# A change to a kernel

A Trainium2 kernel in Tile. Each change is traced through the code before it is run; then its result is given, and at the end why.

## The inputs

From the reference program:

~~~python
D_MODEL = 1024
BATCH = 1
SEQ = 2048
DEPTH = 1
CHUNK = 64
HEAD_DIM = 64
D_RWKV = 512
D_ATT = 512
D_MIX = D_RWKV + D_ATT
N_RWKV_HEADS = D_RWKV // HEAD_DIM
N_ATT_HEADS = D_ATT // HEAD_DIM
LORA_W = 64
LORA_A = 64
N_LEFT_CHUNKS = 8
BAND = (N_LEFT_CHUNKS + 1) * CHUNK
REL_CLIP = 128
N_REL = CHUNK + REL_CLIP
RMS_EPS = 1e-6
GN_EPS = 64e-5
D_SHIFT = 4 * D_RWKV + LORA_W + LORA_A
D_IN = D_SHIFT + 4 * D_ATT
kernel_name = 'hybrid_rwkv7_chunkattn_adaln_trunk'
_drawn_inputs = setup_inputs
def setup_inputs(seed: int = 0) -> dict:
    key = jax.random.key(seed)
    ks = jax.random.split(key, 22)
    n = lambda i, shape: jax.random.normal(ks[i], shape, jnp.float32)
    L = DEPTH
    return {
        'x': n(0, (BATCH, SEQ, D_MODEL)),
        'c': n(1, (BATCH, D_MODEL)),
        'norm_g': 1.0 + 0.1 * n(2, (L, D_MODEL)),
        'w_ada': n(3, (L, D_MODEL, 3 * D_MODEL)) * (0.5 * D_MODEL ** -0.5),
        'b_ada': 0.02 * n(4, (L, 3 * D_MODEL)),
        'w_in': n(5, (L, D_MODEL, D_IN)) * (D_MODEL ** -0.5),
        'mu_shift': jax.random.uniform(ks[6], (L, D_SHIFT), jnp.float32),
        'w0': -1.0 + 0.5 * n(7, (L, D_RWKV)),
        'w2': n(8, (L, LORA_W, D_RWKV)) * (0.5 * LORA_W ** -0.5),
        'a0': 0.5 * n(9, (L, D_RWKV)),
        'a2': n(10, (L, LORA_A, D_RWKV)) * (0.5 * LORA_A ** -0.5),
        'k_k': 0.85 + 0.05 * n(11, (L, D_RWKV)),
        'k_a': 1.0 + 0.05 * n(12, (L, D_RWKV)),
        'r_k': 0.1 * n(13, (L, N_RWKV_HEADS, HEAD_DIM)),
        'lnx_g': 1.0 + 0.1 * n(14, (L, D_RWKV)),
        'lnx_b': 0.02 * n(15, (L, D_RWKV)),
        'q_norm_g': 1.0 + 0.1 * n(16, (L, HEAD_DIM)),
        'k_norm_g': 1.0 + 0.1 * n(17, (L, HEAD_DIM)),
        'rel_bias': 0.5 * n(18, (L, N_ATT_HEADS, N_REL)),
        'w_out': n(19, (L, D_MIX, D_MODEL)) * (D_MIX ** -0.5),
    }
def setup_inputs(seed=0):
    import zlib
    import numpy as np
    out = dict(_drawn_inputs(seed))
    spreads = {}
    factors = {'b_ada': 4.614,
     'w2': 5.488,
     'k_k': 40.344,
     'k_a': 7.012,
     'lnx_g': 5.127,
     'lnx_b': 27.27,
     'q_norm_g': 8.0,
     'k_norm_g': 8.0,
     'rel_bias': 8.0}
    for name, (base, spread) in spreads.items():
        noise = np.random.default_rng([zlib.crc32(name.encode()), seed]).standard_normal(out[name].shape)
        drawn = base * np.exp(spread * noise) if base else spread * noise
        out[name] = jnp.asarray(drawn.astype(out[name].dtype))
    for name, factor in factors.items():
        out[name] = (out[name] * factor).astype(out[name].dtype)
    return out
~~~

## The kernel

This version passes the check below. Parts that the changes do not touch are left out, as marked.

~~~python
import math
from contextlib import ExitStack, nullcontext
import numpy as np
import concourse.bass as bass
import concourse.tile as tile
from concourse import mybir
F32 = mybir.dt.float32
F32R = mybir.dt.float32r
BF16 = mybir.dt.bfloat16
AF = mybir.ActivationFunctionType
ALU = mybir.AluOpType
AX = mybir.AxisListType
PSUM = bass.MemoryType.PSUM
DRAM = bass.MemoryType.DRAM
P = 128
TCARGS = dict(schedule_with_timeline_sim=True)
S = 2048
D = 1024
KT = D // P
NP = 4
TA = 512
TR = 256
NCB = TR // 64
C0 = math.exp(-0.5)
BIG = 1e30
SC = {}
# ... lines 27 to 31 left out
NSC = _o
F0, F1, NPRE = 0, 0.95, 1
CS = {}
# ... lines 35 to 38 left out
NCS = _o
NCP = CS["ma"][0]
# ... lines 41 to 54 left out
def body(tc, nc, x, xT, wi, wadaT, wo, sc, cst, bx, w2, a2, cb, eyes, outT):
    ctx = ExitStack()
    with ctx:
        pool = lambda name, st=ctx, **k: st.enter_context(tc.tile_pool(name=name, **k))
# ... lines 59 to 62 left out
        y_d = dp.tile([NP, P, S], F32, name="y_d")
        ar_d = dp.tile([NP, P, 2 * S], F32, name="ar_d")
        kb_d = dp.tile([NP, P, 2 * S], F32, name="kb_d")
        bv_d = dp.tile([NP, P, S], F32, name="bv_d")
        v_d = dp.tile([NP, P, S], F32, name="v_d")
        sg_d = dp.tile([NP, P, S], F32, name="sg_d")
        sct = cp.tile([P, NSC], F32, name="sct")
        nc.sync.dma_start(out=sct, in_=sc)
        cs = cp.tile([P, NCP], F32, name="cs")
# ... lines 72 to 74 left out
        C = lambda n: cs[:, CS[n][0]:CS[n][1]]
        ident = C("ident")
        dv = cp.tile([P, 44], F32, name="dv")
        _d = [0]
        def derived(w):
            o = _d[0]
            _d[0] += w
            return dv[:, o:o + w]
        nhalf = cp.tile([P, 16], F32, name="nhalf")
        nc.gpsimd.memset(nhalf, -0.5)
        def sub(eng, out, full, hi):
            eng.tensor_tensor(out=out, in0=full, in1=hi.bitcast(F32), op=ALU.subtract)
        def split_half(src, q):
            raw = wx.tile([P, 512], F32, name="raw", tag="raw", bufs=3)
            nc.sync.dma_start(out=raw, in_=src[:, q * 512:(q + 1) * 512])
            hi = wx.tile([P, 512], F32R, name="whi", tag="whi", bufs=3)
            nc.scalar.copy(out=hi, in_=raw)
            lo = wx.tile([P, 512], F32R, name="wlo", tag="wlo", bufs=3)
            sub(nc.gpsimd, lo, raw, hi)
            return hi, lo
        def gemm_k(ps, w, h, k, kw, first, last):
            (wh, wl), (hh, hl) = w, h
            f = slice(kw * P, kw * P + P)
            nc.tensor.matmul(ps, lhsT=wh[:, f], rhs=hh[:, k, :], start=first, stop=False)
            nc.tensor.matmul(ps, lhsT=wh[:, f], rhs=hl[:, k, :], start=False, stop=False)
            nc.tensor.matmul(ps, lhsT=wl[:, f], rhs=hh[:, k, :], start=False, stop=last)
        def gemm(ps, src, h):
            ws = [split_half(src, q) for q in range(2)]
            for k in range(KT):
                gemm_k(ps, ws[k // 4], h, k, k % 4, k == 0, k == KT - 1)
        modv = cp.tile([P, 24], F32, name="modv")
        wcall = cp.tile([P, NP, S // 64], F32, name="wcall")
        def mod_part(wp, sil, ms):
            for m in ms:
                w = wp.tile([P, D], F32, name="wada", bufs=7)
                nc.sync.dma_start(out=w, in_=wadaT[m])
                nc.vector.tensor_tensor_reduce(out=w, in0=w, in1=sil, scale=1.0, scalar=0.0, op0=ALU.mult, op1=ALU.add,
                                               accum_out=modv[:, m:m + 1])
                nc.vector.tensor_tensor(out=modv[:, m:m + 1], in0=modv[:, m:m + 1], in1=col("bada", m), op=ALU.add)
# ... lines 114 to 116 left out
def q_setup(tc, nc, e):
    eyes, pool, dp, C, ar_d, kb_d, y_d = (e[k] for k in ("eyes", "pool", "dp", "C", "ar_d", "kb_d", "y_d"))
    wo, xT, outT, psp, modv, split_half, gemm_k, sub = (e[k] for k in ("wo", "xT", "outT", "psp", "modv", "split_half", "gemm_k", "sub"))
    xa_d = dp.tile([KT, P, S], F32, name="xa_d")
    rq = pool("rq", e["ctx"], bufs=1, side="right")
    NB = S // TR
    l_d = dp.tile([NB, NCB * 2 * 8, 32, 32], F32, name="l_d")
    xt_d = dp.tile([NB, NCB * 2 * 8, 32, 32], F32, name="xt_d")
    blk_st = {}
    pace = [None]
    def load2(name, src, b):
        o = rq.tile([P, NP, NCB, 2, 64], F32, name=name, bufs=2)
        nc.sync.dma_start(out=o.rearrange("p k a b c -> p k (a b c)"),
                          in_=src[:, :, 2 * b * TR:2 * (b + 1) * TR].rearrange("k p t -> p k t"))
        return o
    def diag(b, q, blk):
        o = 64 - 64 * q + 32 * blk
        return blk_st[b]["g"][o:o + 32, :, q::2, 64 + 32 * blk:96 + 32 * blk]
    def dview(d, b, q, blk):
        return d[b].rearrange("(c k h q) s t -> k q s c h t", c=NCB, k=2, q=2)[blk, q]
    def prefetch(b):
        blk_st[b] = dict(ar=load2("ar", ar_d, b), kb=load2("kb", kb_d, b))
    def qmat(b, psa):
# ... lines 140 to 142 left out
        ar, kb = s_["ar"], s_["kb"]
        g = rq.tile([P, NCB, 8, P], F32, name="g", bufs=2)
# ... lines 145 to 158 left out
    def inv(b):
        lt = rq.tile([P, 32, 32], F32, name="lt", bufs=1)
        xt = rq.tile([P, 16, 32], F32, name="xtt", bufs=1)
# ... lines 162 to 167 left out
        pd = rq.tile([P, 512], F32, name="pd", bufs=1)
# ... lines 169 to 182 left out
    def y_att(b):
        yh = rq.tile([P, 4, 512], F32R, name="yh", bufs=1)
        yl = rq.tile([P, 4, 512], F32R, name="yl", bufs=1)
        for k in range(4):
            r = rq.tile([P, 512], F32, name="yraw", bufs=2)
            nc.sync.dma_start(out=r, in_=y_d[k, :, b * 512:b * 512 + 512])
            nc.scalar.copy(out=yh[:, k, :], in_=r)
            sub(nc.gpsimd, yl[:, k, :], r, yh[:, k, :])
        return yh, yl
    def output(b, half, y=None, t0=0, n=512):
# ... lines 193 to 197 left out
        for m in range(KT):
            w = split_half(wo[m], half)
            xt = rq.tile([P, 512], F32, name="xres", bufs=3)[:, 0:n]
            nc.sync.dma_start(out=xt, in_=src[m, :, tsl])
            ps = psp.tile([P, 512], F32, name="ps_out", tag="pj")[:, 0:n]
            for k in range(4):
                with (tc.issue_after(pace[0].ins) if pace[0] is not None else nullcontext()):
                    gemm_k(ps, w, (yh, yl), k, k, k == 0, k == 3)
                if k == 1:
                    yield
            nc.vector.scalar_tensor_tensor(out=xt, in0=ps, scalar=modv[:, 16 + m:17 + m], in1=xt, op0=ALU.mult, op1=ALU.add)
            nc.gpsimd.dma_start(out=dst[m, :, tsl], in_=xt)
            yield
    return dict(st=blk_st, qmat=qmat, inv=inv, output=output, pace=pace)
def seq(*gs):
    for g in gs:
        yield from g
def run(*items):
    N = 60
    done = [0] * len(items)
    for i in range(1, N + 1):
        for j, (g, n, f0, f1) in enumerate(items):
            want = int(n * min(1.0, max(0.0, (i / N - f0) / (f1 - f0))) + 1e-6)
            while done[j] < want:
                next(g, None)
                done[j] += 1
def drain(g):
    for _ in g:
        pass
def phase_a(tc, nc, e):
    x, xT, wi, bx, cst, cb, w2, a2 = (e[k] for k in ("x", "xT", "wi", "bx", "cst", "cb", "w2", "a2"))
    C, col, cols, ident, derived = (e[k] for k in ("C", "col", "cols", "ident", "derived"))
    g1, modv, wcall, nhalf, psp, wx, pool = (e[k] for k in ("g1", "modv", "wcall", "nhalf", "psp", "wx", "pool"))
    y_d, ar_d, kb_d, bv_d, v_d, sg_d = (e[k] for k in ("y_d", "ar_d", "kb_d", "bv_d", "v_d", "sg_d"))
    gemm, mod_part, sub = (e[k] for k in ("gemm", "mod_part", "sub"))
    st = ExitStack()
    with st:
# ... lines 235 to 239 left out
        def W(name):
            return ap.tile([P, 520], F32, name=name, tag="w", bufs=10)[:, 0:512]
        def pst(name):
            return ps_t.tile([P, 512], F32, name=name, tag="pt")
        def psm(name):
            return pst(name)
        def TT(o, i0, i1, eng=nc.vector):
            eng.tensor_tensor(out=o, in0=i0, in1=i1, op=ALU.mult)
        def TS(eng, o, i, a, b):
            eng.tensor_scalar(out=o, in0=i, scalar1=a, scalar2=b, op0=ALU.mult, op1=ALU.add)
        c8 = lambda t: t.rearrange("p (c t) -> p c t", t=64)
        def bcast_t(name, rb):
            pr = pst(name)
            for i in range(4):
                nc.tensor.transpose(pr[:, i * P:(i + 1) * P], rb[:, i * P:(i + 1) * P], ident)
            return pr
        def load_x(b):
            ss = ap.tile([P, 8], F32, name="ss", bufs=2)
            for i in range(8):
                xt = ap.tile([P, 512], F32, name="xt", tag="xt", bufs=2)
                nc.sync.dma_start(out=xt, in_=x[4 * b + i // 2, :, (i % 2) * 512:(i % 2) * 512 + 512])
                nc.scalar.activation(xt, xt, AF.Square, accum_out=ss[:, i:i + 1])
            s4 = ap.tile([P, 4], F32, name="s4", bufs=2)
            nc.vector.tensor_tensor(out=s4, in0=ss[:, 0::2], in1=ss[:, 1::2], op=ALU.add)
            nc.vector.tensor_scalar(out=s4, in0=s4, scalar1=1.0 / D, scalar2=1e-6, op0=ALU.mult, op1=ALU.add)
            r4 = ap.tile([P, 4], F32, name="r4", bufs=2)
            nc.gpsimd.tensor_tensor(out=r4, in0=s4, in1=nhalf[:, 0:4], op=ALU.pow)
            rb = W("rbx")
            nc.scalar.copy(out=rb.rearrange("p (a b) -> p a b", b=P), in_=r4.unsqueeze(2).broadcast_to([P, 4, P]))
            return rb
        def finish_x(rb):
            pr = bcast_t("ps_rx", rb)
            rsb = W("rsb")
            nc.scalar.copy(out=rsb, in_=pr)
            return rsb
        def build_k(b, k, rsb, h):
            hh, hl = h
            t = W("hx")
            nc.sync.dma_start(out=t, in_=xT[k, :, b * TA:b * TA + TA])
            nc.vector.scalar_tensor_tensor(out=t, in0=t, scalar=g1[:, k:k + 1], in1=rsb, op0=ALU.mult, op1=ALU.mult)
            nc.scalar.activation(hh[:, k, :], t, AF.Identity, bias=modv[:, k:k + 1])
            nc.vector.scalar_tensor_tensor(out=hl[:, k, :], in0=t, scalar=modv[:, k:k + 1], in1=hh[:, k, :].bitcast(F32),
                                           op0=ALU.add, op1=ALU.subtract)
        def h_tiles():
            return (ap.tile([P, KT, 512], F32R, name="hh"), ap.tile([P, KT, 512], F32R, name="hl"))
        def build_h(b, rb):
            rsb = finish_x(rb)
            h = h_tiles()
            for k in range(KT):
                build_k(b, k, rsb, h)
            return h
        mst = ExitStack()
        mp = pool("mp", mst, bufs=1, side="right")
        sil = mp.tile([P, D], F32, name="sil")
        nc.sync.dma_start(out=sil, in_=cb)
        sth = mp.tile([P, D], F32, name="sth", tag="wada", bufs=7)
        nc.scalar.activation(sth, sil, AF.Tanh, scale=0.5)
        nc.vector.tensor_scalar(out=sth, in0=sth, scalar1=0.5, scalar2=0.5, op0=ALU.mult, op1=ALU.add)
        nc.vector.tensor_tensor(out=sil, in0=sth, in1=sil, op=ALU.mult)
        rsb = finish_x(load_x(0))
        h0 = h_tiles()
        for k in range(KT):
            mod_part(mp, sil, (8 + k, k))
            nc.vector.scalar_tensor_tensor(out=g1[:, k:k + 1], in0=modv[:, 8 + k:9 + k], scalar=1.0, in1=col("ng", k),
                                           op0=ALU.add, op1=ALU.mult)
            build_k(0, k, rsb, h0)
        mod_part(mp, sil, range(16, 24))
        mst.close()
        aq = pool("aq", ast, bufs=1, side="right")
        kc = aq.tile([P, NP, 2, 1024], F32R, name="kc")
        vc = aq.tile([P, 8, 8, P], F32R, name="vc")
        zero = W("zero")[:, 0:P]
        nc.gpsimd.memset(zero, 0.0)
        pth = aq.tile([P, 6, 256], F32R, name="pth")
        ptl = aq.tile([P, 6, 256], F32R, name="ptl")
        for t in (pth, ptl):
            nc.vector.tensor_copy(out=t[:, 0, P:256], in_=zero)
            nc.vector.tensor_copy(out=t[:, 5, 0:P], in_=zero)
        carry = ap.tile([P, 17], F32, name="carry")
        nc.gpsimd.memset(carry, 0.0)
        omu, hw0, ha0, ka5, ka1, qg8 = derived(17), derived(4), derived(4), derived(4), derived(4), derived(1)
        TS(nc.vector, omu, cols("mu"), -1.0, 1.0)
# ... lines 322 to 327 left out
        for src in (w2, a2):
# ... lines 329 to 331 left out
            hi, lo = (ap.tile([P, 512], F32R, name=f"lw{len(lws)}{i}") for i in range(2))
            nc.scalar.copy(out=hi, in_=lw)
            sub(nc.vector, lo, lw, hi)
            lws.append((hi, lo))
        def lora_mm(ps, q, p):
            for i in range(2):
                nc.tensor.matmul(ps, lhsT=lws[q][i][:, p * P:(p + 1) * P], rhs=lor[0][q], start=(i == 0), stop=(i == 1))
        bones = ap.tile([P, P], F32R, name="bonesr")
        bo = W("bo")[:, 0:P]
        nc.sync.dma_start(out=bo, in_=cst[:, CS["bones"][0]:CS["bones"][1]])
        nc.vector.tensor_copy(out=bones, in_=bo)
        mab = aq.tile([P, 640], F32, name="mab")
        nc.sync.dma_start(out=mab, in_=cst[:, NCP:NCP + 640])
        ma, mb = mab[:, 0:384], mab[:, 384:640]
        def head_sums(sq, name, n):
            sm = psm(name)
            for i in range(4):
                nc.tensor.matmul(sm[:, n + 2 * i:n + 2 * i + 2], lhsT=sq[:, i * P:(i + 1) * P], rhs=C("bo2"), start=True, stop=True)
            return sm
        def WR(name):
            return ap.tile([P, 520], F32R, name=name, tag="w", bufs=10)[:, 0:512]
        def proj(b, p, h, hold):
            kcol = slice((b % 2) * TA, (b % 2) * TA + TA)
            qk, sqs = [], []
            ms = ap.tile([P, 16], F32, name="ms", bufs=2)
            def sums(j):
                sm = head_sums(sqs[j], "ps_sm", 0)
                nc.vector.tensor_scalar(out=ms[:, 8 * j:8 * j + 8], in0=sm[:, 0:8], scalar1=1.0 / 64, scalar2=1e-6,
                                        op0=ALU.mult, op1=ALU.add)
            for j, base in ((0, 17), (1, 21)):
                ps = psp.tile([P, 512], F32, name="ps_qk", tag="pj")
# ... lines 363 to 366 left out
                nc.scalar.activation(sq, ps, AF.Square)
                sqs.append(sq)
                sb = W("qkraw")
                nc.scalar.activation(sb, ps, AF.Identity, scale=(qg8 if j == 0 else cols("kg")))
                qk.append(sb)
                yield
            ps = psp.tile([P, 512], F32, name="ps_v", tag="pj")
            gemm(ps, wi[25 + p], h)
            sums(1)
            vt = W("vt")
            nc.scalar.copy(out=vt, in_=ps)
            rq = ap.tile([P, 16], F32, name="rq", bufs=2)
            nc.gpsimd.tensor_tensor(out=rq, in0=ms, in1=nhalf, op=ALU.pow)
            rbs = []
            for j in range(2):
                rb = W("rb")
                nc.scalar.copy(out=c8(rb), in_=rq[:, 8 * j:8 * j + 8].unsqueeze(2).broadcast_to([P, 8, 64]))
                rbs.append(rb)
            yield
            ps = psp.tile([P, 512], F32, name="ps_g", tag="pj")
# ... lines 387 to 389 left out
            sg = aq.tile([P, TA], F32, name="sg", bufs=2)
            nc.vector.scalar_tensor_tensor(out=sg, in0=th, scalar=1.0, in1=ps, op0=ALU.add, op1=ALU.mult)
            pv = psm("ps_vt")
            for i in range(4):
                nc.tensor.transpose(pv[:, i * P:(i + 1) * P], vt[:, i * P:(i + 1) * P], ident)
            v0 = 4 * (b % 2)
            pv = pv.rearrange("p (a f) -> p a f", f=P)
            for h2 in range(2):
                hi = vc[:, v0:v0 + 4, 2 * p + h2, 64 * h2:64 * h2 + 64]
                nc.scalar.copy(out=hi, in_=pv[:, :, 64 * h2:64 * h2 + 64])
                sub(nc.vector, vc[:, v0:v0 + 4, 2 * p + h2, 64 - 64 * h2:128 - 64 * h2], pv[:, :, 64 * h2:64 * h2 + 64], hi)
            qs = aq.tile([P, 2, 2, TA], F32R, name="qs", bufs=2)
            for j in range(2):
# ... lines 403 to 405 left out
                for hh_ in range(2):
                    o, t = slice(64 * hh_, 64 * hh_ + 64), slice(64 - 64 * hh_, 128 - 64 * hh_)
                    if j == 0:
                        nc.scalar.copy(out=qs[o, hh_, 0, :], in_=qn[o])
                        nc.scalar.copy(out=qs[t, hh_, 0, :], in_=qn[o])
                        sub(nc.gpsimd, qs[o, hh_, 1, :], qn[o], qs[o, hh_, 0, :])
                        sub(nc.vector, qs[t, hh_, 1, :], qn[o], qs[o, hh_, 0, :])
                    else:
                        nc.scalar.copy(out=kc[o, p, hh_, kcol], in_=qn[o])
                        sub(nc.vector, kc[t, p, hh_, kcol], qn[o], kc[o, p, hh_, kcol])
            nb = aq.tile([P, 2, 256], F32, name="nb", bufs=2)
            nc.sync.dma_start(out=nb, in_=bx[:, 2 * p:2 * p + 2, :])
            for h2 in range(2):
                nc.scalar.activation(nb[:, h2, :], nb[:, h2, :], AF.Identity, scale=-1.0, bias=col("rbc", 2 * p + h2))
            nc.gpsimd.tensor_tensor(out=nb, in0=nb, in1=mb.unsqueeze(1).broadcast_to([P, 2, 256]), op=ALU.add)
            hold.extend((qs, sg, nb))
            yield
        def attn(b, p, hold):
            qs, sg, nb = hold
            tsl = slice(b * TA, b * TA + TA)
            ya = W("ya")
            def score(out, hh_, i, k0, k1):
                while k0 < k1:
                    r0 = k0 % 8
                    n = min(k1 - k0, 8 - r0)
                    for a in range(2):
                        nc.tensor.matmul(out[:, 0:n * P], lhsT=qs[:, hh_, a, i * P:(i + 1) * P],
                                         rhs=kc[:, p, hh_, r0 * P:(r0 + n) * P], start=(a == 0), stop=(a == 1))
                    out = out[:, n * P:]
                    k0 += n
            for u in range(2):
                po = ps_o.tile([P, 2, 256], F32, name="ps_o", tag="o")
                ls = aq.tile([P, 4], F32, name="ls", bufs=2)
                j0 = 4 * b + 2 * u
                m0 = max(0, 4 - j0)
                for hh_ in range(2):
                    hd = 2 * p + hh_
                    for v in range(2):
# ... lines 444 to 446 left out
                        sp = aq.tile([P, 640], F32, name="sp", bufs=2)
                        mn = ap.tile([P, 2], F32, name="mn", bufs=4)
                        if na:
                            sa = ps_s.tile([P, 512], F32, name="ps_sa", tag="sa")
                            score(sa, hh_, i, ka, kb)
                        sbk = ps_s.tile([P, 512], F32, name="ps_sb", tag="sb")
                        score(sbk, hh_, i, kb, j + 1)
                        if na:
                            m_ap = ma[:, 0:na] if j >= 4 else ma[:, 64:64 + na]
                            nc.vector.tensor_tensor_reduce(out=sp[:, 0:na], in0=sa[:, 0:na], in1=m_ap, scale=1.0, scalar=3e38,
                                                           op0=ALU.add, op1=ALU.min, accum_out=mn[:, 0:1])
                        nc.vector.tensor_tensor_reduce(out=sp[:, na:na + nbk], in0=sbk[:, 0:nbk], in1=nb[:, hh_, 256 - nbk:256],
                                                       scale=1.0, scalar=(mn[:, 0:1] if na else 3e38),
                                                       op0=ALU.add, op1=ALU.min, accum_out=mn[:, 1:2])
                        n = na + nbk
                        nc.scalar.activation(sp[:, 0:n], sp[:, 0:n], AF.Exp, scale=-1.0, bias=mn[:, 1:2],
                                             accum_out=ls[:, 2 * v + hh_:2 * v + hh_ + 1])
                        nk = n // P
                        for lo in range(0, nk, 3):
                            hi = min(nk, lo + 3)
                            pp = pst("ps_pt").rearrange("p (a b) -> p a b", b=P)[:, 0:hi - lo, :]
                            for kk in range(lo, hi):
                                nc.tensor.transpose(pp[:, kk - lo, :], sp[:, kk * P:(kk + 1) * P], ident)
                            m1 = ka - j0 + 4 + lo
                            ph = pth[:, m1:m1 + hi - lo, v * P:(v + 1) * P]
                            nc.scalar.copy(out=ph, in_=pp)
                            sub(nc.vector, ptl[:, m1:m1 + hi - lo, v * P:(v + 1) * P], pp, ph)
                        yield
                    for m in range(m0, 6):
                        wv_ = vc[:, (j0 - 4 + m) % 8, hd, :]
                        nc.tensor.matmul(po[:, hh_, :], lhsT=wv_, rhs=pth[:, m, :], start=(m == m0), stop=False)
                        nc.tensor.matmul(po[:, hh_, :], lhsT=wv_, rhs=ptl[:, m, :], start=False, stop=(m == 5))
                rl = aq.tile([P, 4], F32, name="rl", bufs=2)
                nc.vector.reciprocal(rl, ls)
                rb = W("rbl")[:, 0:256]
                nc.scalar.copy(out=c8(rb), in_=rl.unsqueeze(2).broadcast_to([P, 4, 64]))
                yt = W("yt")[:, 0:256]
                nc.scalar.copy(out=yt[0:64], in_=po[64:128, 0, :])
                nc.scalar.copy(out=yt[64:128], in_=po[0:64, 1, :])
                yu = ya[:, 256 * u:256 * u + 256]
                for h2 in range(2):
                    hr = slice(64 * h2, 64 * h2 + 64)
                    nc.vector.tensor_tensor(out=yu[hr], in0=po[hr, h2, :], in1=yt[hr], op=ALU.add)
                pr = psm("ps_of")
                for v in range(2):
                    nc.tensor.transpose(pr[:, v * P:(v + 1) * P], rb[:, v * P:(v + 1) * P], ident)
                TT(yu, yu, pr[:, 0:256])
                nc.vector.scalar_tensor_tensor(out=yu, in0=yu, scalar=0.5, in1=sg[:, 256 * u:256 * u + 256], op0=ALU.mult, op1=ALU.mult)
            nc.sync.dma_start(out=y_d[p, :, tsl], in_=ya)
        def shift(b, ft, h, out):
            ps = psp.tile([P, 512], F32, name="ps_r", tag="pj")
            gemm(ps, wi[ft], h)
            mu = col("mu", ft)
            nc.scalar.activation(out, ps, AF.Identity, scale=omu[:, ft:ft + 1])
            nc.vector.scalar_tensor_tensor(out=out[:, 0:1], in0=carry[:, ft:ft + 1], scalar=mu, in1=out[:, 0:1],
                                           op0=ALU.mult, op1=ALU.add)
            nc.vector.scalar_tensor_tensor(out=out[:, 1:512], in0=ps[:, 0:511], scalar=mu, in1=out[:, 1:512],
                                           op0=ALU.mult, op1=ALU.add)
            nc.scalar.copy(out=carry[:, ft:ft + 1], in_=ps[:, 511:512])
        lor = [None]
        def rproj(b, p, h):
            tsl = slice(b * TA, b * TA + TA)
            tsl2 = slice(2 * b * TA, 2 * b * TA + 2 * TA)
            if p == 0:
                lo = W("lora")
                shift(b, 16, h, lo)
                nc.scalar.activation(lo[0:64], lo[0:64], AF.Tanh)
                lor[0] = [ap.tile([P, TA], F32R, name=f"lora{q}", bufs=1) for q in range(2)]
                for q in range(2):
                    hr = slice(64 * q, 64 * q + 64)
                    hi = lor[0][q][0:64]
                    nc.scalar.copy(out=hi, in_=lo[hr])
                    sub(nc.vector, lor[0][q][64:128], lo[hr], hi)
            yield
            k1 = W("k1")
# ... lines 522 to 529 left out
            ms = ap.tile([P, 8], F32, name="msk", bufs=2)
            nc.vector.tensor_scalar(out=ms, in0=sm[:, 0:8], scalar1=1e-24, scalar2=None, op0=ALU.max)
            rk_ = ap.tile([P, 8], F32, name="rkn", bufs=2)
            nc.gpsimd.tensor_tensor(out=rk_, in0=ms, in1=nhalf[:, 0:8], op=ALU.pow)
            rb = W("rbk")
            nc.scalar.copy(out=c8(rb), in_=rk_.unsqueeze(2).broadcast_to([P, 8, 64]))
            pl = pst("ps_l")
            lora_mm(pl, 0, p)
# ... lines 538 to 544 left out
            TS(nc.vector, sig, sig, 0.5, 0.5)
            nc.vector.tensor_tensor_scan(sig, C("scan"), sig, 0.0, ALU.mult, ALU.add)
            wt = ap.tile([P, 520], F32, name="wt", tag="w", bufs=10).rearrange("p (c t) -> p c t", t=65)
            nc.gpsimd.memset(wt[:, :, 0:1], 1.0)
            nc.scalar.activation(wt[:, :, 1:65], c8(sig), AF.Exp, scale=-C0)
            wv = W("wv")
            nc.scalar.activation(wv, sig, AF.Exp, scale=C0)
            nc.gpsimd.tensor_copy(out=wcall[:, p, 8 * b:8 * b + 8], in_=wt[:, :, 64])
            yield
            kf = W("kf")
            TS(nc.vector, kf, ta, ka5[:, p:p + 1], ka1[:, p:p + 1])
            TS(nc.vector, ta, ta, -0.5, -0.5)
            TT(kf, kf, k1, nc.gpsimd)
            ar = ap.tile([P, 8, 2, 64], F32, name="art", bufs=1)
            TT(ar[:, :, 0, :], c8(r1), wt[:, :, 1:65])
            nc.vector.scalar_tensor_tensor(out=r1, in0=r1, scalar=col("rk", p), in1=kf, op0=ALU.mult, op1=ALU.mult)
            rks = WR("rkh"), WR("rkl")
            nc.scalar.copy(out=rks[0], in_=r1)
            sub(nc.gpsimd, rks[1], r1, rks[0])
            yield
            v1 = W("v1")
# ... lines 566 to 569 left out
            kk = W("kkn")
            nc.vector.scalar_tensor_tensor(out=kk, in0=k1, scalar=col("kk", p), in1=pr, op0=ALU.mult, op1=ALU.mult)
            TT(ar[:, :, 1, :], c8(kk), wt[:, :, 0:64])
            nc.sync.dma_start(out=ar_d[p, :, tsl2], in_=ar.rearrange("p a b c -> p (a b c)"))
            TT(ta, ta, kk)
            kb = ap.tile([P, 8, 2, 64], F32, name="kbt", bufs=1)
            for q in range(2):
                hr = slice(64 * q, 64 * q + 64)
                TT(kb[hr, :, 1 - q, :], c8(ta)[hr], c8(wv)[hr])
                TT(kb[hr, :, q, :], c8(kf)[hr], c8(wv)[hr])
            nc.sync.dma_start(out=kb_d[p, :, tsl2], in_=kb.rearrange("p a b c -> p (a b c)"))
            yield
            gr = W("gr")
            shift(b, 12 + p, h, gr)
            yield
            pb = psm("ps_b")
            for i in range(2):
                nc.tensor.matmul(pb, lhsT=bones, rhs=rks[i], start=(i == 0), stop=(i == 1))
            bv = W("bv")
            TT(bv, pb, v1)
            nc.sync.dma_start(out=bv_d[p, :, tsl], in_=bv)
            th = W("thr")
            nc.scalar.activation(th, gr, AF.Tanh, scale=0.5)
            nc.vector.scalar_tensor_tensor(out=gr, in0=th, scalar=1.0, in1=gr, op0=ALU.add, op1=ALU.mult)
            nc.sync.dma_start(out=sg_d[p, :, tsl], in_=gr)
        prev = None
        nblk = S // TA
        for b in range(nblk):
            h = h0 if b == 0 else build_h(b, rb_next)
            for p in range(NP):
                hold = []
# ... lines 601 to 611 left out
                if prev is not None:
                    items.append((prev, 8, F0, F1))
                run(*items)
                for it in items[::-1]:
# ... lines 616 to 625 left out
            drain(g)
        att0 = q["output"](0, 1)
        for _ in range(6):
            next(att0)
        return q, att0
def phase_r(tc, nc, e, q_, att0):
    C, col, ident = (e[k] for k in ("C", "col", "ident"))
    nhalf, pool, wcall, sub = (e[k] for k in ("nhalf", "pool", "wcall", "sub"))
    bv_d, v_d, sg_d = (e[k] for k in ("bv_d", "v_d", "sg_d"))
    NB = S // TR
    st = ExitStack()
    with st:
        rp = pool("rp", st, bufs=1)
        ps_m = pool("ps_mr", st, bufs=2, space=PSUM)
        ps_y = pool("ps_y", st, bufs=1, space=PSUM)
        ps_u = pool("ps_u", st, bufs=2, space=PSUM)
        psm = lambda name: ps_m.tile([P, 512], F32, name=name, tag="m")
        blk_st, qmat, inv, output = q_["st"], q_["qmat"], q_["inv"], q_["output"]
        yrw = {}
        pace = q_["pace"]
        def load1(name, src, b, bufs):
            o = rp.tile([P, NP, TR], F32, name=name, bufs=bufs)
            nc.sync.dma_start(out=o, in_=src[:, :, b * TR:(b + 1) * TR].rearrange("k p t -> p k t"))
            return o
        def pre(n):
            b, c = divmod(n, NCB)
            s_ = blk_st[b]
            if c == 0:
                s_["gg"] = load1("gg", sg_d, b, 2)
                s_["bv"] = load1("bv", bv_d, b, 2)
                s_["vf"] = load1("vf", v_d, b, 2)
            pk = psm("ps_kt")
            for p in range(NP):
                nc.tensor.transpose(pk[:, p * P:(p + 1) * P], s_["kb"][:, p, c, :, :].rearrange("p a b -> p (a b)"), ident)
            kt = rp.tile([P, 8, 64], F32, name="kt", bufs=2)
            nc.scalar.copy(out=kt.rearrange("p a b -> p (a b)"), in_=pk)
            if c % 2 == 0:
                pv = psm("ps_vr")
                for p in range(NP):
                    nc.tensor.transpose(pv[:, p * P:(p + 1) * P], s_["vf"][:, p, c * 64:(c + 2) * 64], ident)
                pv = pv.rearrange("p (a b) -> p a b", b=64)
                uvs = []
                for d in range(2):
                    uv = rp.tile([P, 8, 64], F32, name="uv", bufs=4)
                    for q in range(2):
                        nc.scalar.copy(out=uv[64 * q:64 * q + 64, q::2, :], in_=pv[64 * d:64 * d + 64, q::2, :])
                    uvs.append(uv)
                s_["uv"] = uvs
            uv = s_["uv"][c % 2]
            yield
            g = s_["g"][:, c]
            x1 = rp.tile([P, 4, 32], F32, name="x1", bufs=1)
            t1 = rp.tile([P, 4, 32], F32, name="mg", bufs=1)
            pms = []
            for q in range(2):
                a = 64 - 64 * q
                nc.vector.transpose(out=x1[a:a + 32], in_=g[a:a + 32, q::2, 64:96])
            for q in range(2):
                a = 64 - 64 * q
                pm = ps_u.tile([P, 4, 32], F32, name=f"ps_mg{q}", tag="u")
                pms.append(pm)
                for i in range(4):
                    nc.tensor.matmul(pm[a + 32:a + 64, i, :], lhsT=g[a:a + 32, 2 * i + q, 96:128], rhs=x1[a:a + 32, i, :],
                                     start=(i == 0), stop=(i == 3))
                nc.scalar.copy(out=t1[a + 32:a + 64], in_=pm[a + 32:a + 64])
            yield
            for q in range(2):
                a = 64 - 64 * q
                for i in range(4):
                    nc.tensor.matmul(pms[q][a:a + 32, i, :], lhsT=t1[a + 32:a + 64, i, :], rhs=g[a + 32:a + 64, 2 * i + q, 96:128],
                                     start=(i == 0), stop=(i == 3))
                nc.scalar.copy(out=g[a:a + 32, q::2, 96:128], in_=pms[q][a:a + 32])
            s_[c] = (kt, uv)
        z0 = rp.tile([P, NP, 64], F32, name="z", tag="z", bufs=2)
        nc.gpsimd.memset(z0, 0.0)
        def chain(nchunk):
            z = z0
            ys = None
            pend = None
            yield from pre(0)
            for n in range(nchunk):
                b, c = divmod(n, NCB)
                s_ = blk_st[b]
                ar, g = s_["ar"], s_["g"][:, c]
                kt, uv = s_[c]
                pys = []
                pb = rp.tile([P, 4, 64], F32, name="pb", bufs=2)
                for q in range(2):
                    hr = slice(64 * q, 64 * q + 64)
                    ho = slice(64 - 64 * q, 128 - 64 * q)
                    py = ps_y.tile([P, NP, 64], F32, name=f"ps_py{q}", tag=f"y{q}")
                    pys.append(py)
                    for i in range(NP):
                        nc.tensor.matmul(py[ho, i, :], lhsT=g[hr, 2 * i + q, 64:128], rhs=uv[hr, 2 * i + q, :], start=(i == 0), stop=False)
                    for i in range(NP):
                        nc.tensor.matmul(py[ho, i, :], lhsT=ar[hr, i, c, 1, :], rhs=z[hr, i, :], start=False, stop=(i == 3))
                    if q == 0:
                        nc.scalar.copy(out=pb[ho], in_=py[ho])
                    else:
                        nc.vector.tensor_copy(out=pb[ho], in_=py[ho])
                yield
                nx = pre(n + 1) if n + 1 < nchunk else iter(())
                next(nx, None)
                yield
                for q in range(2):
                    ho = slice(64 - 64 * q, 128 - 64 * q)
                    pu = ps_u.tile([P, NP, 64], F32, name=f"ps_u{q}", tag="u")
                    for i in range(NP):
                        pace[0] = nc.tensor.matmul(pu[ho, i, :], lhsT=g[ho, 2 * i + q, 64:128], rhs=pb[ho, i, :], start=(i == 0), stop=(i == 3))
                    if q == 0:
                        nc.scalar.copy(out=uv[ho, q::2, :], in_=pu[ho])
                    else:
                        nc.vector.tensor_copy(out=uv[ho, q::2, :], in_=pu[ho])
                yield
                if pend is not None:
                    gn2(*pend)
                    pend = None
                yield
                pz = ps_u.tile([P, NP, 64], F32, name="ps_z", tag="u")
                for q in range(2):
                    hr = slice(64 * q, 64 * q + 64)
                    for i in range(NP):
                        pace[0] = nc.tensor.matmul(pz[hr, i, :], lhsT=kt[:, 2 * i + q, :], rhs=uv[:, 2 * i + q, :], start=(i == 0), stop=(i == 3))
                za = rp.tile([P, NP, 64], F32, name="za", bufs=1)
                nc.vector.tensor_tensor(out=za, in0=pz, in1=z, op=ALU.add)
                zn = rp.tile([P, NP, 64], F32, name="z", tag="z", bufs=2)
                nc.vector.tensor_tensor(out=zn, in0=za, in1=wcall[:, :, n].unsqueeze(2).broadcast_to([P, NP, 64]), op=ALU.mult)
                yield
                if c % 2 == 0:
                    ys = rp.tile([P, 8, 64], F32, name="ys", bufs=2)
                yr = slice(64 * (c % 2), 64 * (c % 2) + 64)
                for q in range(2):
                    hr = slice(64 * q, 64 * q + 64)
                    for i in range(NP):
                        nc.tensor.matmul(pys[q][hr, i, :], lhsT=ar[hr, i, c, 0, :], rhs=z[hr, i, :], start=(i == 0), stop=False)
                    for i in range(NP):
                        nc.tensor.matmul(pys[q][hr, i, :], lhsT=g[:, 2 * i + q, 0:64], rhs=uv[:, 2 * i + q, :],
                                         start=False, stop=(i == 3))
                    nc.scalar.copy(out=ys[yr, q::2, :], in_=pys[q][hr])
                z = zn
                next(nx, None)
                yield
                if c % 2 == 1:
                    rs = gn1(ys)
                    pend = (ys, rs, s_["gg"], s_["bv"], slice((c - 1) * 64, (c + 1) * 64), b * TR + (c - 1) * 64)
                next(nx, None)
                yield
            gn2(*pend)
        bc = lambda t: t.unsqueeze(2).broadcast_to([P, 8, 64])
        def gn1(ys):
            s1 = rp.tile([P, 8], F32, name="s1", bufs=2)
            nc.vector.tensor_reduce(out=s1, in_=ys, axis=AX.X, op=ALU.add)
            nc.vector.tensor_scalar(out=s1, in0=s1, scalar1=-1.0 / 64, scalar2=None, op0=ALU.mult)
            nc.gpsimd.tensor_tensor(out=ys, in0=ys, in1=bc(s1), op=ALU.add)
            ysq = rp.tile([P, 8, 64], F32, name="ysq", bufs=1)
            nc.scalar.activation(ysq, ys, AF.Square)
            s2 = rp.tile([P, 8], F32, name="s2", bufs=2)
            nc.vector.tensor_reduce(out=s2, in_=ysq, axis=AX.X, op=ALU.add)
            nc.vector.tensor_scalar(out=s2, in0=s2, scalar1=1.0 / 64, scalar2=64e-5, op0=ALU.mult, op1=ALU.add)
            rs = rp.tile([P, 8], F32, name="rsg", bufs=2)
            nc.gpsimd.tensor_tensor(out=rs, in0=s2, in1=nhalf[:, 0:8], op=ALU.pow)
            return rs
        def gn2(ys, rs, gg, bv, cc, ts0):
            nc.vector.tensor_tensor(out=ys, in0=ys, in1=bc(rs), op=ALU.mult)
            pf = psm("ps_yf")
            for p in range(NP):
                nc.tensor.transpose(pf[:, p * P:(p + 1) * P], ys[:, 2 * p:2 * p + 2, :].rearrange("p a b -> p (a b)"), ident)
            yf = rp.tile([P, NP, P], F32, name="yf", bufs=2)
            for p in range(NP):
                nc.scalar.activation(yf[:, p, :], pf[:, p * P:(p + 1) * P], AF.Identity, scale=col("lg", p), bias=col("lb", p))
            nc.vector.tensor_tensor(out=yf, in0=yf, in1=bv[:, :, cc], op=ALU.add)
            nc.vector.scalar_tensor_tensor(out=yf, in0=yf, scalar=0.5, in1=gg[:, :, cc], op0=ALU.mult, op1=ALU.mult)
            b, t0 = divmod(ts0, 512)
            if t0 == 0:
                yrw[b] = (rp.tile([P, 4, 512], F32R, name="yrh", bufs=2), rp.tile([P, 4, 512], F32R, name="yrl", bufs=2))
            yh, yl = (t[:, :, t0:t0 + P] for t in yrw[b])
            nc.scalar.copy(out=yh, in_=yf)
            sub(nc.gpsimd, yl, yf, yh)
        rw = lambda b, t0=0, n=512: output(b, 0, yrw[b], t0, n)
        def filler():
            for b, half in ((1, 1), (2, 1), (0, 0), (3, 1), (1, 0), (2, 0)):
                yield from (output(b, 1) if half else rw(b))
            yield from rw(3, 0, 256)
        fill = seq(att0, filler())
        ch = chain(S // 64)
        next(ch)
        next(ch)
        for b in range(NB):
            items = [(ch, 28, 0, 1), (fill, 14 if b < NB - 1 else 30, 0, 1)]
            if b + 1 < NB:
                items += [(qmat(b + 1, psm), 9, 0, 0.15), (inv(b + 1), 13, 0.15, 0.5)]
            run(*items)
            for g in items[2:]:
                drain(g[0])
        drain(fill)
        drain(ch)
        drain(rw(3, 256, 256))
_OUT = (KT, P, S)
def layout(a):
    f = {k: np.ascontiguousarray(np.asarray(v)) for k, v in a.items()}
    fm = lambda v: v.reshape(-1, P).T
    x = f["x"][0]
    wt = lambda w: w.reshape(KT, P, -1, P).transpose(2, 1, 0, 3).reshape(-1, P, D)
    rb = f["rel_bias"][0]
    dup = lambda v: np.concatenate([v, v])[:, None]
    parts = {
        "ng": fm(f["norm_g"][0]), "bada": fm(f["b_ada"][0]), "mu": fm(f["mu_shift"][0]), "w0": fm(f["w0"][0]),
        "a0": fm(f["a0"][0]), "kk": fm(f["k_k"][0]), "ka": fm(f["k_a"][0]), "rk": fm(f["r_k"][0].reshape(-1)),
        "lg": fm(f["lnx_g"][0]), "lb": fm(f["lnx_b"][0]), "qg": dup(f["q_norm_g"][0]), "kg": dup(f["k_norm_g"][0]),
        "rbc": np.broadcast_to(rb[:, 191], (P, 8)),
    }
    dist = 128 + np.arange(P)[:, None] - np.arange(256)[None, :]
    idx = np.clip(dist, -63, 128) + 63
    return {
        "x": x.reshape(16, P, D), "xT": x.T.reshape(KT, P, S), "wi": wt(f["w_in"][0]), "wadaT": f["w_ada"][0].T.reshape(24, P, D),
        "wo": wt(f["w_out"][0]), "sc": np.concatenate([parts[n] for n in SC], axis=1), "cst": consts(),
        "cb": np.broadcast_to(f["c"][0], (P, D)), "bx": rb[:, idx].transpose(1, 0, 2), "w2": f["w2"][0], "a2": f["a2"][0],
        "eyes": np.repeat(np.eye(32, dtype=np.float32).reshape(16, 2, 32).transpose(1, 0, 2).reshape(2, 512), 64, axis=0),
    }
def kernel(**inputs):
    import concourse.bacc as bacc
    from concourse.bass_utils import run_bass_kernel_spmd as run
    nc = bacc.Bacc("TRN2", target_bir_lowering=False, num_devices=1)
    arrays, args = {}, {}
    for n, v in layout(inputs).items():
        v = np.ascontiguousarray(v)
        arrays["in_" + n] = v
        args[n] = nc.dram_tensor("in_" + n, v.shape, mybir.dt.from_np(v.dtype), kind="ExternalInput").ap()
    args["outT"] = nc.dram_tensor("out_0", _OUT, F32, kind="ExternalOutput").ap()
# ... lines 855 to 860 left out
~~~

## The check

Each version is built for the chip and then run in the instruction-level simulator with its race detector on. The run must end, and the outputs must be finite and agree with the reference within bounds. A version can fail by a data race, a semaphore race, a deadlock, NaN or inf, wrong values, a read of memory that it has not written, or a refusal by the build. The simulator fills memory that was never written with NaN and refuses most reads of bytes that still belong to an earlier tile. Tile gives a tile its slot at its first write; tiles of one tag take their slots in the order in which the code first writes them, while other ready work may be reordered; a deadlock over slots is found when the kernel is built.

## Change 1, to the kernel above

~~~diff
--- before.py
+++ after.py
@@ -698,6 +698,9 @@
             s_[c] = (kt, uv)
         z0 = rp.tile([P, NP, 64], F32, name="z", tag="z", bufs=2)
         nc.gpsimd.memset(z0, 0.0)
+        zbd = [rp.tile([P, NP, 2, 64], F32, name=f"zbd{i}") for i in range(2)]
+        for t in zbd:
+            nc.gpsimd.memset(t, 0.0)
         def chain(nchunk):
             z = z0
             ys = None
@@ -708,21 +711,16 @@
                 s_ = blk_st[b]
                 ar, g = s_["ar"], s_["g"][:, c]
                 kt, uv = s_[c]
-                pys = []
                 pb = rp.tile([P, 4, 64], F32, name="pb", bufs=2)
+                py = ps_y.tile([P, NP, 2, 64], F32, name="ps_py", tag="y", bufs=2)
                 for q in range(2):
                     hr = slice(64 * q, 64 * q + 64)
-                    ho = slice(64 - 64 * q, 128 - 64 * q)
-                    py = ps_y.tile([P, NP, 64], F32, name=f"ps_py{q}", tag=f"y{q}")
-                    pys.append(py)
                     for i in range(NP):
-                        nc.tensor.matmul(py[ho, i, :], lhsT=g[hr, 2 * i + q, 64:128], rhs=uv[hr, 2 * i + q, :], start=(i == 0), stop=False)
-                    for i in range(NP):
-                        nc.tensor.matmul(py[ho, i, :], lhsT=ar[hr, i, c, 1, :], rhs=z[hr, i, :], start=False, stop=(i == 3))
-                    if q == 0:
-                        nc.scalar.copy(out=pb[ho], in_=py[ho])
-                    else:
-                        nc.vector.tensor_copy(out=pb[ho], in_=py[ho])
+                        nc.tensor.matmul(py[:, i, q, :], lhsT=g[hr, 2 * i + q, :], rhs=uv[hr, 2 * i + q, :], start=(i + q == 0), stop=False)
+                for i in range(NP):
+                    nc.tensor.matmul(py[:, i], lhsT=ar[:, i, c].rearrange("p a b -> p (a b)"), rhs=zbd[n % 2][:, i], start=False, stop=(i == 3))
+                nc.scalar.copy(out=pb[64:128], in_=py[64:128, :, 0, :])
+                nc.vector.tensor_copy(out=pb[0:64], in_=py[64:128, :, 1, :])
                 yield
                 nx = pre(n + 1) if n + 1 < nchunk else iter(())
                 next(nx, None)
@@ -749,19 +747,21 @@
                 za = rp.tile([P, NP, 64], F32, name="za", bufs=1)
                 nc.vector.tensor_tensor(out=za, in0=pz, in1=z, op=ALU.add)
                 zn = rp.tile([P, NP, 64], F32, name="z", tag="z", bufs=2)
-                nc.vector.tensor_tensor(out=zn, in0=za, in1=wcall[:, :, n].unsqueeze(2).broadcast_to([P, NP, 64]), op=ALU.mult)
+                wb = wcall[:, :, n].unsqueeze(2).broadcast_to([P, NP, 64])
+                for q in range(2):
+                    hr = slice(64 * q, 64 * q + 64)
+                    nc.vector.tensor_tensor(out=zbd[(n + 1) % 2][hr, :, q, :], in0=za[hr], in1=wb[hr], op=ALU.mult)
+                nc.gpsimd.tensor_tensor(out=zn, in0=za, in1=wb, op=ALU.mult)
                 yield
                 if c % 2 == 0:
                     ys = rp.tile([P, 8, 64], F32, name="ys", bufs=2)
                 yr = slice(64 * (c % 2), 64 * (c % 2) + 64)
                 for q in range(2):
-                    hr = slice(64 * q, 64 * q + 64)
+                    ho = slice(64 - 64 * q, 128 - 64 * q)
                     for i in range(NP):
-                        nc.tensor.matmul(pys[q][hr, i, :], lhsT=ar[hr, i, c, 0, :], rhs=z[hr, i, :], start=(i == 0), stop=False)
-                    for i in range(NP):
-                        nc.tensor.matmul(pys[q][hr, i, :], lhsT=g[:, 2 * i + q, 0:64], rhs=uv[:, 2 * i + q, :],
-                                         start=False, stop=(i == 3))
-                    nc.scalar.copy(out=ys[yr, q::2, :], in_=pys[q][hr])
+                        nc.tensor.matmul(py[0:64, i, q, :], lhsT=g[ho, 2 * i + q, 0:64], rhs=uv[ho, 2 * i + q, :],
+                                         start=False, stop=(i + q == 4))
+                nc.scalar.copy(out=ys[yr], in_=py[0:64].rearrange("p a b c -> p (a b) c"))
                 z = zn
                 next(nx, None)
                 yield
@@ -777,7 +777,7 @@
             nc.vector.tensor_reduce(out=s1, in_=ys, axis=AX.X, op=ALU.add)
             nc.vector.tensor_scalar(out=s1, in0=s1, scalar1=-1.0 / 64, scalar2=None, op0=ALU.mult)
             nc.gpsimd.tensor_tensor(out=ys, in0=ys, in1=bc(s1), op=ALU.add)
-            ysq = rp.tile([P, 8, 64], F32, name="ysq", bufs=1)
+            ysq = rp.tile([P, 8, 64], F32, name="ysq", tag="yf", bufs=2)
             nc.scalar.activation(ysq, ys, AF.Square)
             s2 = rp.tile([P, 8], F32, name="s2", bufs=2)
             nc.vector.tensor_reduce(out=s2, in_=ysq, axis=AX.X, op=ALU.add)
@@ -790,7 +790,7 @@
             pf = psm("ps_yf")
             for p in range(NP):
                 nc.tensor.transpose(pf[:, p * P:(p + 1) * P], ys[:, 2 * p:2 * p + 2, :].rearrange("p a b -> p (a b)"), ident)
-            yf = rp.tile([P, NP, P], F32, name="yf", bufs=2)
+            yf = rp.tile([P, NP, P], F32, name="yf", tag="yf", bufs=2)
             for p in range(NP):
                 nc.scalar.activation(yf[:, p, :], pf[:, p * P:(p + 1) * P], AF.Identity, scale=col("lg", p), bias=col("lb", p))
             nc.vector.tensor_tensor(out=yf, in0=yf, in1=bv[:, :, cc], op=ALU.add)
~~~

### Trace

1. The diff, hunk by hunk.
- Hunk 1: adds two SBUF tiles `zbd0`, `zbd1` of shape [128, 4, 2, 64] fp32 in `rp`, 2048 bytes per partition each, zeroed by GpSimd.
- Hunk 2: the PSUM tiles `y0`, `y1` become one `py` [128, 4, 2, 64] fp32, tag "y", `bufs=2`. Eight matmuls with 128 output partitions, four `ar`×`zbd` matmuls, two copies into `pb`.
- Hunk 3: `zbd[(n + 1) % 2]` gets its diagonal blocks on VectorE; `zn` moves to GpSimd; the last matmuls contract only over `ho` into `py[0:64]`; one copy into `ys[yr]`.
- Hunks 4 and 5: `ysq` and `yf` share tag "yf" with two slots.

2. PSUM space. Before: tags y0 and y1, one slot each, each padded to a bank, so two banks. After: 4·2·64·4 = 2048 bytes, one bank, two slots, so two banks. The count is unchanged.

3. SBUF space. Added 4096 bytes for `zbd`; removed the separate `ysq` slot of 8·64·4 = 2048 bytes. Net growth is 2048 bytes per partition. The pools of `body` are partly left out, so the total cannot be formed.

4. Tag "yf". Both tiles hold 2048 bytes. Order of first writes: `ysq` (gn1 at n=1), `yf` (gn2 at n=2), `ysq` (n=3), `yf` (n=4), and lastly `ysq` at n=31 and `yf` in the final `gn2(*pend)`. `ysq` is last read by the reduce into `s2` inside gn1; `yf` by `sub(nc.gpsimd, yl, yf, yh)` inside gn2. Each tile is dead before the tile two places later is written, so no slot cycle arises here.

5. Slots of tag "y". `py` of chunk n is last read by the copy into `ys`, written in the code before the first matmul of chunk n+1. Two slots are enough.

6. Does the arithmetic survive? Rows 64:128 of `py[:, i, q, :]` get `g[hr, 2i+q, 64:128]`ᵀ·`uv[hr]`, as before. Rows 0:64 get `g[hr, 2i+q, 0:64]`ᵀ·`uv[hr]`, the `hr` half of the old 128-row contraction. The `ho` half is added in hunk 3 after `uv[ho]` is filled from `pu`. The reads of `uv[hr, 2i+q]` touch only the bytes that `pre` wrote with `uv[64 * q:64 * q + 64, q::2, :]`. The old final matmul read all of `g[:, 2 * i + q, 0:64]`, so those bytes have a writer.

7. The `zbd` product. `lhsT=ar[:, i, c]` flattened to `(a b)` gives output rows 0:64 from `ar[.., 0, :]` and rows 64:128 from `ar[.., 1, :]`. `zbd[n % 2][:, i]` holds z in `[hr, :, q, :]` and zero elsewhere, so column block q sums only over `hr`. At n=0, `zbd0` is all zero, matching `z0`. Chunk 0 writes `zbd1`, chunk 1 reads it; chunk 30 writes `zbd1`, chunk 31 reads it. The off-diagonal blocks are never written after the memset. The values agree with the old code.

8. Copies out. `pb[64:128]` takes q=0 (`ho` = 64:128) and `pb[0:64]` takes q=1, both from rows 64:128, as the `pu` matmuls expect. The shifted copy has one input. In `ys[yr]` the flattened index is 2i+q, the same as the old `q::2`. The ScalarE and VectorE reads share bank and quadrants, and Tile serializes same-bank pairs of two engines within a tensor.

9. Written bits. The Trainium skill, "PSUM — Partial Sum Buffer", states that a first matmul clears the bits of the whole bank on the quadrants it writes, and that later matmuls overwrite where the bit is clear. `start=(i + q == 0)` fires once, on 128 partitions, so all four quadrants are cleared. The other seven matmuls use disjoint columns and overwrite. The `zbd` matmuls and the final ones add onto set bits. One start per bank and quadrant is an idiom that works.

10. Stop flags. `stop=(i == 3)` ends the `zbd` group, and matmuls with `start=False` follow in hunk 3, ending at `i + q == 4` (i=3, q=1). The stop flag leaves the bits set, so the sums continue correctly. The old code began its second phase with a new start; how the builder treats a continuation after a stop is not printed.

11. New operands. GpSimd `zn` reads `za` and `wb`, both SBUF, so no PSUM operand. The VectorE writes take `za[hr]` and `wb[hr]`, which start in the same quadrant. The matmul outputs are 64 or 128 columns, inside one bank.

12. Neighbours on TensorE: do two row tiles write one bank? In hunk 2, q=0 has `lhsT=g[0:64, ...]`, `rhs=uv[0:64, ...]`, K=64 at row position 0. q=1 has both operands at partition 64, row position 64. All eight write `py[:, i, q, :]`: one bank, all four quadrants. The matmul (q=0, i=3) is followed directly by (q=1, i=0), with no copy between them. The same skill page on PSUM states that different row tiles cannot access one bank at the same time, that software must synchronise them, and that such a pair raised the collision error at four or more fp32 columns. These write 64.

13. Is there a line that closes it? The Trainium skill, "TensorE: Matmul & The Clock Gate", states that matmuls start and end in program order, but that those in distinct row groups run concurrently, a few nanoseconds apart. Order therefore does not separate them. Tile gives two TensorE instructions queue order only. The two matmuls write disjoint columns and read different inputs, so no data dependency links them. A semaphore wait on (q=1, i=0) for its `uv` input waits on ScalarE, not on the end of the q=0 matmul. The old code closed this with `tag=f"y{q}"`, a bank per row tile, and that line is removed.

14. The same pattern in hunk 3: q=0 contracts over rows 64:128, q=1 over rows 0:64, both into `py[0:64]`, quadrants 0 and 1 of the same bank. The per-q copy into `ys` now stands after both loops. This is a second unguarded pair in every chunk. The unchanged `pz` matmuls contract over all 128 rows and are not such a pair.

15. Weighing. Values, slots and bank count hold (steps 2 to 9). The SBUF growth and the stop flag rest on unseen matter and are only possible refusals. The fault that the printed lines show is the bank conflict between row tiles in `py`, present from n=0 on every schedule, first at (q=0, i=3) against (q=1, i=0). The forecast is a failure as a data race, a PSUM bank conflict.

Verdict before the run: it fails with a data race (chance of passing: 17 in 100).

### Result

The version failed with a data race.

~~~text
PsumBankConflict: PSUM bank conflict (core 0): PE WRITE(ps_py_12316) and the earlier PE WRITE(ps_py_12316) both use PSUM bank 4, partitions 0-31, and nothing orders them: the earlier instruction is PE instruction #5646 and engine PE is only synchronized with PE instructions through #5634. PSUM collision: two Tensor Engine matmuls from different row tiles (stationary operands at SBUF partitions 0 and 64, tiling mode 64x128) write the same PSUM bank quadrant (partitions 0-127 and 0-127) without ordering. The PE array runs different row tiles of one tiling mode concurrently; on trn2 this is NRT error 1004 (PSUM_COLLISION) at 4 or more fp32 columns per matmul and silently wrong sums at 1-2 columns.
Prior Instruction I-12320 :  PE Matmult out=[dt.float32@ps_py_12316_set+384:[[512, 128], [1, 64]]] in=[dt.float32@uv_12270_set+384:[[512, 64], [1, 64]], dt.float32@g_11752_set+768:[[4096, 64], [1, 128]]] start_tensor_calc=False stop_tensor_calc=False tile_size=(64, 128) tile_position=(0, 0) 
Current Instruction I-12321 :  PE Matmult out=[dt.float32@ps_py_12316_set+64:[[512, 128], [1, 64]]] in=[dt.float32@uv_12270_set+32832:[[512, 64], [1, 64]], dt.float32@g_11752_set+262272:[[4096, 64], [1, 128]]] start_tensor_calc=False stop_tensor_calc=False tile_size=(64, 128) tile_position=(64, 0) 
~~~

## Trying a fix

Steps 12 to 14 found it: I-12320 and I-12321 are (q=0, i=3) and (q=1, i=0), row positions 0 and 64, both writing ps_py_12316 in bank 4 with nothing ordering them. Each q needs its own bank, in hunk 3 also.

~~~diff
--- before.py
+++ after.py
@@ -713,13 +713,15 @@
                 kt, uv = s_[c]
                 pb = rp.tile([P, 4, 64], F32, name="pb", bufs=2)
-                py = ps_y.tile([P, NP, 2, 64], F32, name="ps_py", tag="y", bufs=2)
+                pys = [ps_y.tile([P, NP, 64], F32, name=f"ps_py{q}", tag=f"y{q}") for q in range(2)]
                 for q in range(2):
                     hr = slice(64 * q, 64 * q + 64)
                     for i in range(NP):
-                        nc.tensor.matmul(py[:, i, q, :], lhsT=g[hr, 2 * i + q, :], rhs=uv[hr, 2 * i + q, :], start=(i + q == 0), stop=False)
-                for i in range(NP):
-                    nc.tensor.matmul(py[:, i], lhsT=ar[:, i, c].rearrange("p a b -> p (a b)"), rhs=zbd[n % 2][:, i], start=False, stop=(i == 3))
-                nc.scalar.copy(out=pb[64:128], in_=py[64:128, :, 0, :])
-                nc.vector.tensor_copy(out=pb[0:64], in_=py[64:128, :, 1, :])
+                        nc.tensor.matmul(pys[q][:, i, :], lhsT=g[hr, 2 * i + q, :], rhs=uv[hr, 2 * i + q, :], start=(i == 0), stop=False)
+                for q in range(2):
+                    for i in range(NP):
+                        nc.tensor.matmul(pys[q][:, i, :], lhsT=ar[:, i, c].rearrange("p a b -> p (a b)"), rhs=zbd[n % 2][:, i, q, :],
+                                         start=False, stop=(i == 3))
+                nc.scalar.copy(out=pb[64:128], in_=pys[0][64:128])
+                nc.vector.tensor_copy(out=pb[0:64], in_=pys[1][64:128])
                 yield
                 nx = pre(n + 1) if n + 1 < nchunk else iter(())
@@ -760,7 +762,7 @@
                     ho = slice(64 - 64 * q, 128 - 64 * q)
                     for i in range(NP):
-                        nc.tensor.matmul(py[0:64, i, q, :], lhsT=g[ho, 2 * i + q, 0:64], rhs=uv[ho, 2 * i + q, :],
-                                         start=False, stop=(i + q == 4))
-                nc.scalar.copy(out=ys[yr], in_=py[0:64].rearrange("p a b c -> p (a b) c"))
+                        nc.tensor.matmul(pys[q][0:64, i, :], lhsT=g[ho, 2 * i + q, 0:64], rhs=uv[ho, 2 * i + q, :],
+                                         start=False, stop=(i == 3))
+                    nc.scalar.copy(out=ys[yr, q::2, :], in_=pys[q][0:64])
                 z = zn
                 next(nx, None)
~~~

Adjacent row tiles now write different banks. Inside one bank the later row tile needs `uv[ho]`, which follows `pu`, `pb` and the first phase, and the next chunk's first write waits for the `ys` copy. The PSUM count stays at two banks, and one start per bank clears all quadrants. Remaining risks are the 2048-byte SBUF growth, the continuation after a stop flag, and a mix of 64-row and 128-row matmuls, which the old kernel also had. Chance of passing: 82 in 100.

The patched version stopped with an error in the simulator.

~~~text
RuntimeError: I-12463: start=False matmul into ps_py0_12316 outside an open accumulation group in that PSUM bank (none started, already stopped, or the data belongs to another group): missing start=True?
~~~

### A second try, on top of the first

The first try's banks per q removed the reported conflict, and a second fault that it hid now shows. The message refuses a `start=False` matmul, I-12463, into ps_py0_12316. The `ar` by `zbd` loop ends with `stop=(i == 3)`, which closes the group before `pb` is copied. Later the loop with `lhsT=g[ho, 2 * i + q, 0:64]` adds into `pys[q]` with `start=False`, so likely its first matmul is I-12463; step 10 left this open. Change 1 brought it by dropping the start of the old second phase. A start there would clear the bits and lose the stored half. Withholding the stop would make `pb` read an open group. A repair needs a complete second group: the `ho` half gets its own `ps_u` tile per q and is added to the stored half through `pb`, free once `pu` has read it. The same holds for q=1.

~~~diff
--- before.py
+++ after.py
@@ -761,8 +761,10 @@
                 for q in range(2):
                     ho = slice(64 - 64 * q, 128 - 64 * q)
+                    nc.scalar.copy(out=pb[ho], in_=pys[q][0:64])
+                    pw = ps_u.tile([P, NP, 64], F32, name=f"ps_w{q}", tag="u")
                     for i in range(NP):
-                        nc.tensor.matmul(pys[q][0:64, i, :], lhsT=g[ho, 2 * i + q, 0:64], rhs=uv[ho, 2 * i + q, :],
-                                         start=False, stop=(i == 3))
-                    nc.scalar.copy(out=ys[yr, q::2, :], in_=pys[q][0:64])
+                        nc.tensor.matmul(pw[ho, i, :], lhsT=g[ho, 2 * i + q, 0:64], rhs=uv[ho, 2 * i + q, :],
+                                         start=(i == 0), stop=(i == 3))
+                    nc.vector.tensor_tensor(out=ys[yr, q::2, :], in0=pw[ho], in1=pb[ho], op=ALU.add)
                 z = zn
                 next(nx, None)
~~~

Each group now opens with a start, ends with a stop and is read only afterwards. The two `pw` tiles take the existing two slots of tag "u" before `pre` writes `pms`, and the row tiles stay in separate banks. No tile is added in SBUF. The adds read `pw[ho]` and `pb[ho]` at equal partitions and write shifted, as printed code does. Remaining risks are slot order and a later fault that the simulator had not reached. Chance of passing: 85 in 100.

The patched version passed the check.

The run confirms both repairs together, in the check's simulator and not on a chip. The patch cures the bank conflict: adjacent row tiles write separate banks. No run tested `stop=False` on the `zbd` loop with the mid-group read, so it is not shown that a repair needs a complete second group: the hardware allows a synchronised read of a partial sum in the middle of a group. The adds write shifted only where `ho` and `yr` differ, which is one `q` in each chunk. Given up are the four 128-column `zbd` matmuls (now eight of 64), the second slot of tag "y" and the single `ys` copy, now two `pb` copies and two adds.

## Why change 1 failed

The deciding rule stands in the message and in the Trainium skill, "PSUM — Partial Sum Buffer": different row tiles of one tiling mode must not write one bank quadrant without synchronisation. That page reports error 1004 at 4 or more fp32 columns and these write 64, so a chip would be expected to raise that error (not run). The old code protected these lines with `tag=f"y{q}"`, which gave each 64-row tile its own bank.

The second fault has another rule: as the message puts it, the simulator refuses a `start=False` matmul outside an open accumulation group in that PSUM bank; here the group was already stopped. The same page says that `last_mm` has no observable effect on trn2 and that the written bits stay set. The refusal is therefore stricter than the measured behaviour of the chip, and the second repair meets the check rather than a fault that a chip is shown to have. The old second phase met it by opening its own group with `start=(i == 0)`.

The trace in hindsight. Step 12 decided it, naming the pair in the message; step 13 showed that nothing orders them.

The 2048 bytes of SBUF growth (step 3) were not refused by the build. The continuation of step 10 passed the build as well, but the simulator refused it once the first fault was gone. The step had left the builder's treatment open, and step 15 rightly listed the stop flag as a possible refusal. The second pair of step 14 was never reported, and is likely a conflict by the same rule.

The patched version ran to the comparison. That bears out the row halves of step 6 and the block-diagonal product of step 7 in the form the patch gives them. The two slots of step 5 and the single start of step 9 no longer exist there.

To carry over. When a change merges per-half PSUM tiles into one bank, list the start partition and row count of the operands of every matmul that writes it. Matmuls from different row tiles of one tiling mode into the same bank quadrant need a cure such as separate banks or quadrants, a wait on completion or an explicit drain between them, or a full 128-row contraction, even when their columns are disjoint. List the start and stop flags too: as the message puts it, the simulator refuses a `start=False` matmul outside an open accumulation group in that PSUM bank, as here after the group's stop.
